# Earlier RMS statistics inside the streamed projection, initial x loads moved to the gpsimd queue, and a k-outer first half of the conv output projection

A Trainium2 kernel in raw Bass for eight cores, reviewed for correctness before it was run.

## The reference

~~~python
import jax, jax.numpy as jnp
from jax import lax
import numpy as np
D_MODEL = 2048
BATCH = 4
SEQ = 4096
DEPTH = 1
POOL_WIDTH = D_MODEL // 2
POOL_WINDOWS = (2, 4, 8, 16)
N_POOL_GROUPS = len(POOL_WINDOWS)
POOL_GROUP = POOL_WIDTH // N_POOL_GROUPS
CONV_WIDTH = D_MODEL // 2
CONV_KERNEL = 31
D_FF = ((8 * D_MODEL // 3 + 255) // 256) * 256
N_BRANCHES = 2
IN_WIDTH = POOL_WIDTH + 2 * CONV_WIDTH + N_BRANCHES * D_MODEL
FFN_RESIDUAL_WEIGHT = 0.5
EPS = 1e-6
kernel_name = "gated_pool_conformer_macaron_block"
def rmsnorm(x, g):
    xf = x.astype(jnp.float32)
    y = xf * lax.rsqrt(jnp.mean(xf * xf, axis=-1, keepdims=True) + EPS)
    return (y * g.astype(jnp.float32)).astype(x.dtype)
def layernorm(x, g, b):
    xf = x.astype(jnp.float32)
    mu = jnp.mean(xf, axis=-1, keepdims=True)
    var = jnp.mean(jnp.square(xf - mu), axis=-1, keepdims=True)
    y = (xf - mu) * lax.rsqrt(var + EPS)
    return (y * g.astype(jnp.float32) + b.astype(jnp.float32)).astype(x.dtype)
def swiglu_ffn(h, w_in, w_out):
    gate, up = jnp.split(h @ w_in, 2, axis=-1)
    return (jax.nn.silu(gate) * up) @ w_out
def causal_multiscale_pool(u):
    S = u.shape[1]
    uf = u.astype(jnp.float32)
    cs = jnp.pad(jnp.cumsum(uf, axis=1), ((0, 0), (1, 0), (0, 0)))
    t = jnp.arange(S)
    outs = []
    for g, w in enumerate(POOL_WINDOWS):
        sl = slice(g * POOL_GROUP, (g + 1) * POOL_GROUP)
        lo = jnp.maximum(t + 1 - w, 0)
        window_sum = cs[:, 1:, sl] - jnp.take(cs[:, :, sl], lo, axis=1)
        count = jnp.minimum(t + 1, w).astype(jnp.float32)[None, :, None]
        outs.append(window_sum / count - uf[..., sl])
    return jnp.stack(outs, axis=2).astype(u.dtype)
def causal_depthwise_conv(u, k, b):
    C = u.shape[-1]
    y = lax.conv_general_dilated(
        u, k.reshape(CONV_KERNEL, 1, C).astype(u.dtype),
        window_strides=(1,), padding=[(CONV_KERNEL - 1, 0)],
        dimension_numbers=("NWC", "WIO", "NWC"), feature_group_count=C)
    return y + b
def mixer_block(h, w_in, b_in, pool_w_grp, pool_scale, pool_w_proj,
                conv_dw, conv_b, conv_ln_g, conv_ln_b, conv_w_proj, w_out):
    B, S, _ = h.shape
    z = h @ w_in + b_in
    u_pool = z[..., :POOL_WIDTH]
    u_conv = z[..., POOL_WIDTH:POOL_WIDTH + 2 * CONV_WIDTH]
    g_logits = z[..., POOL_WIDTH + 2 * CONV_WIDTH:]
    pooled = causal_multiscale_pool(u_pool)
    mixed = jnp.einsum("bsgc,gcd->bsgd", pooled, pool_w_grp).reshape(B, S, POOL_WIDTH)
    a = (mixed * pool_scale) @ pool_w_proj
    glu = u_conv[..., :CONV_WIDTH] * jax.nn.sigmoid(u_conv[..., CONV_WIDTH:])
    c = causal_depthwise_conv(glu, conv_dw, conv_b)
    c = jax.nn.silu(layernorm(c, conv_ln_g, conv_ln_b))
    bb = c @ conv_w_proj
    g_a, g_b = jnp.split(g_logits, N_BRANCHES, axis=-1)
    merged = jax.nn.sigmoid(g_a) * a + jax.nn.sigmoid(g_b) * bb
    return merged @ w_out
def setup_inputs(seed: int = 0) -> dict:
    key = jax.random.key(seed)
    ks = jax.random.split(key, 24)
    f32 = jnp.float32
    def nrm(k, shape, fan_in, scale=1.0):
        return (jax.random.normal(k, shape, f32) * (scale * fan_in ** -0.5)).astype(f32)
    def gain(k, shape):
        return (1.0 + 0.02 * jax.random.normal(k, shape, f32)).astype(f32)
    L = DEPTH
    return {
        "x": jax.random.normal(ks[0], (BATCH, SEQ, D_MODEL), f32),
        "ffn1_norm": gain(ks[1], (L, D_MODEL)),
        "ffn1_w_in": nrm(ks[2], (L, D_MODEL, 2 * D_FF), D_MODEL),
        "ffn1_w_out": nrm(ks[3], (L, D_FF, D_MODEL), D_FF),
        "mix_norm": gain(ks[4], (L, D_MODEL)),
        "w_in": nrm(ks[5], (L, D_MODEL, IN_WIDTH), D_MODEL),
        "b_in": (0.02 * jax.random.normal(ks[6], (L, IN_WIDTH), f32)).astype(f32),
        "pool_w_grp": nrm(ks[7], (L, N_POOL_GROUPS, POOL_GROUP, POOL_GROUP), POOL_GROUP),
        "pool_scale": gain(ks[8], (L, POOL_WIDTH)),
        "pool_w_proj": nrm(ks[9], (L, POOL_WIDTH, D_MODEL), POOL_WIDTH),
        "conv_dw": nrm(ks[10], (L, CONV_KERNEL, CONV_WIDTH), CONV_KERNEL),
        "conv_b": (0.02 * jax.random.normal(ks[11], (L, CONV_WIDTH), f32)).astype(f32),
        "conv_ln_g": gain(ks[12], (L, CONV_WIDTH)),
        "conv_ln_b": (0.02 * jax.random.normal(ks[13], (L, CONV_WIDTH), f32)).astype(f32),
        "conv_w_proj": nrm(ks[14], (L, CONV_WIDTH, D_MODEL), CONV_WIDTH),
        "w_out": nrm(ks[15], (L, D_MODEL, D_MODEL), D_MODEL),
        "ffn2_norm": gain(ks[16], (L, D_MODEL)),
        "ffn2_w_in": nrm(ks[17], (L, D_MODEL, 2 * D_FF), D_MODEL),
        "ffn2_w_out": nrm(ks[18], (L, D_FF, D_MODEL), D_FF),
        "final_norm": gain(ks[19], (D_MODEL,)),
    }
def reference(x, ffn1_norm, ffn1_w_in, ffn1_w_out, mix_norm, w_in, b_in,
              pool_w_grp, pool_scale, pool_w_proj, conv_dw, conv_b, conv_ln_g, conv_ln_b,
              conv_w_proj, w_out, ffn2_norm, ffn2_w_in, ffn2_w_out, final_norm):
    for l in range(DEPTH):
        x = x + FFN_RESIDUAL_WEIGHT * swiglu_ffn(rmsnorm(x, ffn1_norm[l]), ffn1_w_in[l], ffn1_w_out[l])
        x = x + mixer_block(rmsnorm(x, mix_norm[l]), w_in[l], b_in[l],
                            pool_w_grp[l], pool_scale[l], pool_w_proj[l],
                            conv_dw[l], conv_b[l], conv_ln_g[l], conv_ln_b[l],
                            conv_w_proj[l], w_out[l])
        x = x + FFN_RESIDUAL_WEIGHT * swiglu_ffn(rmsnorm(x, ffn2_norm[l]), ffn2_w_in[l], ffn2_w_out[l])
    return rmsnorm(x, final_norm)
~~~

## The kernel before

This version passed the check below.

Parts that the change does not touch are left out, as marked.

~~~python
from contextlib import ExitStack
import numpy as np
import concourse.bass as bass
import concourse.mybir as mybir
from concourse.bass_utils import run_bass_kernel_spmd
F32 = mybir.dt.float32
BF16 = mybir.dt.bfloat16
AF = mybir.ActivationFunctionType
ALU = mybir.AluOpType
D = 2048
DFF = 5632
NKD = D // 128
NKF = DFF // 128
SEQ = 4096
BATCH = 4
TOK_CORE = 2048
T = 1024
HALO = 32
WCOL = T + HALO
NT = TOK_CORE // T
POOLW = 1024
CONVW = 1024
KCONV = 31
INW = POOLW + 2 * CONVW + 2 * D
EPS = 1e-6
RING = 4
NBANK = 8
PE, ACT, DVE, POOL, SP = "tensor", "scalar", "vector", "gpsimd", "sync"
ENGS = (PE, ACT, DVE, POOL, SP)
# ... lines 30 to 32 left out
C_NF = C_N3 + NKD
C_BIN = C_NF + NKD
C_PSC = C_BIN + INW // 128
C_CVB = C_PSC + 8
C_LNG = C_CVB + 8
C_LNB = C_LNG + 8
C_CVK = C_LNB + 8
C_MASK = C_CVK + 8 * KCONV
C_EPS = C_MASK + 1
C_INVC = C_EPS + 1
NCST = C_INVC + 4 * HALO
# ... lines 44 to 49 left out
class Prog:
    def __init__(self, nc, stack, dry=False):
        self.nc = nc
        self.stack = stack
# ... lines 54 to 61 left out
    def newsem(self, key):
        if not self.dry:
            self.sems[key] = self.stack.enter_context(self.nc.semaphore("s_" + str(key)))
        self.cnt[key] = 0
        return key
    def _deps(self, eng, reads, writes):
        need = {}
        def add(tok, raw):
# ... lines 70 to 87 left out
        return out
    def op(self, eng, fn, reads=(), writes=(), semkey=None, incval=1):
        if self.dry:
            return None
        waits = self._deps(eng, reads, writes)
        key = semkey if semkey is not None else eng
        self.cnt[key] += incval
        tok = (key, self.cnt[key], eng)
        sems = self.sems
        sem = sems[key]
        def emit(e, waits=waits, fn=fn, sem=sem, incval=incval):
            for k, v in waits:
                e.wait_ge(sems[k], v)
            fn(e).then_inc(sem, incval)
        self.q[eng].append(emit)
        self.n_ops += 1
# ... lines 104 to 108 left out
        return tok
    def wait_for(self, eng, bufs):
        if self.dry:
            return
        waits = self._deps(eng, bufs, ())
        sems = self.sems
        def emit(e, waits=waits):
# ... lines 116 to 128 left out
THIRDS = [(0, 352), (352, 704), (704, 1056)]
HALVES = [(32, 544), (544, 1056)]
PG = 528
NPG = NKF
class WStream:
    def __init__(self, P, ring):
        self.P = P
        self.ring = ring
# ... lines 137 to 139 left out
        self.early = []
    def get(self, wt, k0, nk, c0, gate=()):
        if self.early:
            return self.early.pop(0)
# ... lines 144 to 150 left out
def emit_program(nc, st, dr):
    P = Prog(nc, st)
    def sb(name, shape, dt):
        return st.enter_context(nc.sbuf_tensor(name, shape, dt))
    H = sb("H", [128, NKD, WCOL], BF16)
    BIG = sb("BIG", [128, NPG * PG], F32)
    SG = sb("SG", [128, 8 * PG], F32)
    CST = sb("CST", [128, NCST], F32)
    ONES = sb("ONES", [128, 128], F32)
    NTMP = 4
    TMP = [sb(f"TMP{i}", [128, WCOL], F32) for i in range(NTMP)]
    RS = sb("RS", [128, WCOL], F32)
    ACC = sb("ACC", [128, WCOL], F32)
    ACC2 = sb("ACC2", [128, WCOL], F32)
    GH = sb("GH", [128, 8, HALO], F32)
    UH = sb("UH", [128, 8, 16], F32)
    ring = [sb(f"ring{i}", [128, 16, 256], BF16) for i in range(RING)]
    banks = [st.enter_context(nc.psum_tensor(f"bank{i}", [128, 512], F32)) for i in range(NBANK)]
    W = WStream(P, ring)
    ACTB = BIG[:].bitcast(BF16).rearrange("p (c w) -> p c w", w=WCOL)
    GC = BIG[:, 0:20 * PG].rearrange("p (c w) -> p c w", w=WCOL)
    SGBF = SG[:].bitcast(BF16).rearrange("p (c w) -> p c w", w=WCOL)
    XS = SG[:].rearrange("p (c w) -> p c w", w=WCOL)
    XHV = H[:].rearrange("p c w -> p (c w)").bitcast(F32).rearrange("p (c w) -> p c w", w=WCOL)
    BIGX = BIG[:].rearrange("p (c w) -> p c w", w=WCOL)
# ... lines 176 to 180 left out
    SEGB = [0, 352, 368, 512, 544, 704, 880, 1024, 1056]
# ... lines 182 to 185 left out
    b_bank = [Buf(f"bank{i}") for i in range(NBANK)]
    def seg(bufs, lo, hi):
        return [b for q, b in enumerate(bufs) if SEGB[q] < hi and SEGB[q + 1] > lo]
    def rsb(lo, hi):
# ... lines 190 to 210 left out
    CNPG = [12, 13, 14, 15, 16, 17, 18, 19]
    CSLOT = [8, 9, 0, 1, 2, 3, 4, 5]
    state = {"bank": 0, "tmp": 0, "pe": 0.0, "tm": (0.0, 0.0)}
    held = set()
    def nbank():
        i = state["bank"]
        while i in held:
# ... lines 218 to 229 left out
        return (i * 528, i * 528 + 512)
    def tlb(t, pieces, i):
        if len(pieces) == 3:
            return b_T[t][2 * i:2 * i + 2]
        return b_T[t][3 * i:3 * i + 3]
    P.op(SP, lambda e: e.dma_start(out=CST[:], in_=dr["cst"]), writes=[b_CST], semkey=P.newsem("cload"), incval=16)
    P.op(DVE, lambda e: e.memset(ONES[:], 1.0), writes=[b_ONES])
    xT, outT = dr["xT"], dr["outT"]
    dx = {k: [Buf(f"{k}_{j}") for j in range(NKD)] for k in ("x2", "x3", "x4")}
    b_out = [Buf(f"out{j}") for j in range(NKD)]
    sem_slot = {}
    def slot_sem(kind, s):
        if (kind, s) not in sem_slot:
            sem_slot[(kind, s)] = P.newsem(f"{kind}{s}")
        return sem_slot[(kind, s)]
    def load(dst, dst_b, src, src_b, key):
        P.op(SP, lambda e: e.dma_start(out=dst, in_=src), reads=src_b, writes=dst_b, semkey=key, incval=16)
    def rows(t, j):
        return t[j * 128:(j + 1) * 128, :]
    def mm_group(dsts, s, kb, nk, nkc, m, rhs, pieces):
        def mm(e):
            ins = None
            for kc in range(nk):
                k = kb + kc
                for (lo, hi), d in zip(pieces, dsts):
                    ins = e.matmul(banks[d][:, 0:hi - lo], ring[s][:, kc, m * 128:(m + 1) * 128], rhs(k)[:, lo:hi],
                                   start=(k == 0), stop=(k == nkc - 1))
            return ins
        return mm
    def proj(wt, nkc, c0, rhs, rb, pieces, stream=False, order=None, mid=None):
        dst = [[nbank() for _ in pieces] for m in range(2)]
        step = sum(max(hi - lo, 60) / 2400.0 + 0.0022 for lo, hi in pieces)
        for kb in range(0, nkc, 16):
            nk = min(16, nkc - kb)
            s = W.get(wt, kb, nk, c0)
            if stream:
                ks = order if order is not None else list(range(nk))
                for q, kc in enumerate(ks):
                    def mm(e, s=s, kc=kc, q=q):
                        ins = None
                        for m in range(2):
                            for (lo, hi), d in zip(pieces, dst[m]):
                                ins = e.matmul(banks[d][:, 0:hi - lo], ring[s][:, kc, m * 128:(m + 1) * 128],
                                               rhs(kc)[:, lo:hi], start=(q == 0), stop=(q == nkc - 1))
                        return ins
                    P.op(PE, mm, reads=[W.bufs[s]] + rb(kc), writes=[b_bank[d] for m in range(2) for d in dst[m]])
                    if mid is not None and q in mid:
                        mid[q](dst)
                state["pe"] += 2 * nk * step
                state["tm"] = (state["pe"], state["pe"])
            else:
                deps = [b for k in range(kb, kb + nk) for b in rb(k)]
                tm = []
                for m in range(2):
                    P.op(PE, mm_group(dst[m], s, kb, nk, nkc, m, rhs, pieces), reads=[W.bufs[s]] + deps,
                         writes=[b_bank[d] for d in dst[m]])
                    state["pe"] += nk * step
                    tm.append(state["pe"])
                state["tm"] = tuple(tm)
        return dst
    def rhs_H(k):
        return H[:, k, :]
    def hb(k):
        return [b_H[k]]
    class Finish:
        def __init__(self, acc, b_acc, n, dst, b_dst, lo0):
            self.acc, self.b_acc, self.n, self.dst, self.b_dst, self.lo0 = acc, b_acc, n, dst, b_dst, lo0
            self.at = []
        def mm(self, lo, hi, bnk, off):
            P.op(PE, lambda e: e.matmul(banks[bnk][:, off:off + hi - lo], ONES[:], self.acc[:, lo:hi],
                                        start=True, stop=True),
                 reads=self.b_acc + [b_ONES], writes=[b_bank[bnk]])
            self.at.append((lo, hi, bnk, off))
        def main(self):
            if self.lo0 == 0:
                pcs = [(0, 512), (512, 1024)]
            else:
                pcs = HALVES
            for lo, hi in pcs:
                self.mm(lo, hi, nbank(), 0)
        def rest(self, bnk):
            if self.lo0 == 0:
                self.mm(1024, 1056, bnk, 352)
        def root(self, p0, p1):
            cuts = [0, 352, 512, 704, 1024, 1056] if self.lo0 == 0 else [32, 288, 544, 800, 1056]
            for lo, hi in zip(cuts, cuts[1:]) if p0 == self.lo0 else ():
                a, z, bnk, off = next(q for q in self.at if q[0] <= lo and hi <= q[1])
                b_d = seg(self.b_dst, lo, hi)
                P.op(ACT, lambda e, lo=lo, hi=hi, bnk=bnk, o=off + lo - a: e.activation(
                    out=self.dst[:, lo:hi], in_=banks[bnk][:, o:o + hi - lo], func=AF.Sqrt, bias=cst(C_EPS),
                    scale=1.0 / self.n), reads=[b_bank[bnk], b_CST], writes=b_d + ([b_bank[bnk]] if off else []))
            for lo, hi in zip(cuts, cuts[1:]):
                if lo < p0 or hi > p1:
                    continue
                b_d = seg(self.b_dst, lo, hi)
                P.op(DVE, lambda e, lo=lo, hi=hi: e.reciprocal(out=self.dst[:, lo:hi], in_=self.dst[:, lo:hi]),
                     reads=b_d, writes=b_d)
    def stats_rs(acc, b_acc, lo):
        f = Finish(acc, b_acc, D, RS, b_RSs, lo)
        return {11: lambda dst: f.main(), 15: lambda dst: f.rest(dst[0][0])}, f.root
    class Stats:
        def __init__(self, acc, b_acc, lo, cg):
            self.acc, self.b_acc, self.lo, self.cg = acc, b_acc, lo, cg
            self.k = 0
            self.first = None
            self.pend = []
        def flush(self):
            lo = self.lo
            n = WCOL - lo
            for t in self.pend:
                if self.k == 0:
                    self.first = t
                else:
                    if self.k == 1:
                        in0, in0b = TMP[self.first][:, 0:n], b_T[self.first]
                    else:
                        in0, in0b = self.acc[:, lo:WCOL], self.b_acc
                    P.op(DVE, lambda e, t=t, in0=in0: e.tensor_tensor(out=self.acc[:, lo:WCOL], in0=in0,
                                                                     in1=TMP[t][:, 0:n], op=ALU.add),
                         reads=in0b + b_T[t], writes=self.b_acc)
                self.k += 1
            self.pend = []
        def feed(self, j, x, xb, h_dve=False):
            lo = self.lo
            n = WCOL - lo
            t = ntmp()
            P.op(ACT, lambda e: e.activation(out=TMP[t][:, 0:n], in_=x[:, lo:WCOL], func=AF.Square),
                 reads=xb, writes=b_T[t])
            if self.cg is not None:
                cg = self.cg + j
                if h_dve:
                    P.op(DVE, lambda e: e.tensor_scalar(out=H[:, j, lo:WCOL], in0=x[:, lo:WCOL], scalar1=cst(cg),
                                                        scalar2=None, op0=ALU.mult),
                         reads=xb + [b_CST], writes=[b_H[j]])
                else:
                    P.op(ACT, lambda e: e.activation(out=H[:, j, lo:WCOL], in_=x[:, lo:WCOL], func=AF.Copy,
                                                     scale=cst(cg)), reads=xb + [b_CST], writes=[b_H[j]])
            self.pend.append(t)
    def ffn_in(w_in, pieces, stats0, hooks):
        for b in range(NKF // 2):
            dg = proj(w_in, NKD, b * 256, rhs_H, hb, pieces, stream=(b == 0), mid=stats0[0] if b == 0 else None)
            ts = [ntmp(), ntmp()]
            if b == 0:
                work = [(m, i) for i in range(len(pieces)) for m in range(2)]
            else:
                work = [(m, i) for m in range(2) for i in range(len(pieces))]
            for m, i in work:
                lo, hi = pieces[i]
                if b == 0 and m == 0:
                    stats0[1](lo, hi)
                a, z = tl(pieces, i)
                t = ts[m]
                tb = tlb(t, pieces, i)
                P.op(DVE, lambda e, t=t, a=a, z=z, lo=lo, hi=hi, d=dg[m][i]: e.tensor_tensor(
                    out=TMP[t][:, a:z], in0=banks[d][:, 0:hi - lo], in1=RS[:, lo:hi], op=ALU.mult),
                    reads=[b_bank[dg[m][i]]] + rsb(lo, hi), writes=tb)
                P.op(ACT, lambda e, t=t, a=a, z=z: e.activation(out=TMP[t][:, a:z], in_=TMP[t][:, a:z], func=AF.Silu),
                     reads=tb, writes=tb)
            du = proj(w_in, NKD, DFF + b * 256, rhs_H, hb, pieces)
            for m in range(2):
                for i in range(len(pieces)):
                    lo, hi = pieces[i]
                    a, z = tl(pieces, i)
                    t = ts[m]
                    tb = tlb(t, pieces, i)
                    P.op(DVE, lambda e, t=t, a=a, z=z, lo=lo, hi=hi, d=du[m][i]: e.tensor_tensor(
                        out=TMP[t][:, a:z], in0=banks[d][:, 0:hi - lo], in1=TMP[t][:, a:z], op=ALU.mult),
                        reads=[b_bank[du[m][i]]] + tb, writes=tb)
                for i in range(len(pieces)):
                    lo, hi = pieces[i]
# ... lines 400 to 403 left out
                    P.op(DVE, lambda e, t=t, a=a, z=z, lo=lo, hi=hi, j=j: e.tensor_tensor(
                        out=ACTB[:, j, lo:hi], in0=TMP[t][:, a:z], in1=RS[:, lo:hi], op=ALU.mult),
                        reads=tb + rsb(lo, hi), writes=[pg[j]])
            if b in hooks:
                hooks[b]()
    def out_stage(wt, nkc, rhs, rb, pieces, scale, home, x_load, x_store, stats, side=None, ahead=4, stream=False):
        lo = pieces[0][0]
        for cb in range(NKD // 2):
            dy = proj(wt, nkc, cb * 256, rhs, rb, pieces, stream=stream and cb == 0)
            stats.flush()
            for m in range(2):
                j = 2 * cb + m
                x, xb, _ = home(j)
                for i, (a, z) in enumerate(pieces):
                    P.op(DVE, lambda e, x=x, a=a, z=z, d=dy[m][i]: e.scalar_tensor_tensor(
                        out=x[:, a:z], in0=banks[d][:, 0:z - a], scalar=scale, in1=x[:, a:z],
                        op0=ALU.mult, op1=ALU.add), reads=[b_bank[dy[m][i]]] + xb, writes=xb)
                stats.feed(j, x, xb)
            for m in range(2):
                x_store(2 * cb + m)
            for m in range(2):
                if 2 * cb + m + ahead < NKD:
                    x_load(2 * cb + m + ahead)
            if side is not None:
                side(cb)
        stats.flush()
    def store_to(name, home, lo=HALO):
        def f(j):
            x, xb, key = home(j)
            P.op(SP, lambda e: e.dma_start(out=rows(dr[name], j)[:, lo:WCOL], in_=x[:, lo:WCOL]), reads=xb,
                 writes=[dx[name][j]], semkey=slot_sem("st_", key), incval=16)
        return f
    def load_from(name, home, lo=HALO):
        def f(j):
            x, xb, key = home(j)
            load(x[:, lo:WCOL], xb, rows(dr[name], j)[:, lo:WCOL], [dx[name][j]], slot_sem("ld_", key))
        return f
    def load_input(ti, home, late=()):
        def f(j):
            x, xb, key = home(j)
            if ti == 0:
                load(x[:, 0:WCOL], xb, xT[j * 128:(j + 1) * 128, 0:WCOL], list(late), slot_sem("ld_", key))
            else:
                c0 = HALO + ti * T
                load(x[:, HALO:WCOL], xb, xT[j * 128:(j + 1) * 128, c0:c0 + T], [], slot_sem("ld_", key))
        return f
    def home4(j):
        s = j % 4
        return XS[:, s, :], xsb(s), f"xs{s}"
    def home2(base):
        def f(j):
            s = base + j % 2
            return XS[:, s, :], xsb(s), f"xs{s}"
        return f
    def home_last(j):
        if 4 <= j < 12:
            c = j - 4
            return XHV[:, c, :], [b_H[2 * c], b_H[2 * c + 1]], f"xh{c}"
        if j < 4:
            x, xb = [(RS[:], b_RSs), (ACC2[:], [b_ACC2]), (TMP[2][:], b_T[2]), (TMP[3][:], b_T[3])][j]
            return x, xb, f"xl{j}"
        s = j % 4
        return XS[:, s, :], xsb(s), f"xs{s}"
    def home_big(j):
        return BIGX[:, j, :], [pg[2 * j], pg[2 * j + 1]], f"xb{j}"
    def home_x2(j):
        if j >= 12:
            return home4(j)
        return BIGX[:, 10 + j, :], [pg[20 + 2 * j], pg[21 + 2 * j]], f"xb{10 + j}"
    def mixer(ti, pieces, stats0):
        first = ti == 0
        lo0 = pieces[0][0]
        cv = {"n": 0, "ready": 0, "t": 0.0}
        state["pe"] = 0.0
        def conv_op():
# ... lines 479 to 485 left out
            if i == 0:
                P.op(DVE, lambda e: e.tensor_scalar(
                    out=c[:, HALO:WCOL], in0=g[:, 2:2 + T], scalar1=cst(C_CVK + j * KCONV), scalar2=cst(C_CVB + j),
                    op0=ALU.mult, op1=ALU.add), reads=gb + [b_CST], writes=cb_)
            else:
                P.op(DVE, lambda e: e.scalar_tensor_tensor(
                    out=c[:, HALO:WCOL], in0=g[:, 2 + i:2 + i + T], scalar=cst(C_CVK + j * KCONV + i),
                    in1=c[:, HALO:WCOL], op0=ALU.mult, op1=ALU.add), reads=gb + cb_ + [b_CST], writes=cb_)
        def until(t):
            while cv["n"] < 2 * KCONV * cv["ready"] and cv["t"] + 1.3 <= t + 0.6:
                conv_op()
                cv["t"] += 1.3
# ... lines 498 to 501 left out
        def sig(b_out, out, d, n, cbias):
            P.op(ACT, lambda e: e.activation(out=out, in_=banks[d][:, 0:n], func=AF.Sigmoid, bias=cst(cbias)),
                 reads=[b_bank[d], b_CST], writes=b_out)
        ld2 = load_from("x2", home_x2, lo0)
        for j in range(12):
            ld2(j)
        ORD = [12, 13, 14, 15] + list(range(12))
        for b in range(4):
            da = proj(dr["w_in"], NKD, POOLW + b * 256, rhs_H, hb, pieces, stream=(b in (0, 2)),
                      order=ORD if b == 2 else None, mid=stats0[0] if b == 0 else None)
            tm = state["tm"]
            if b == 0:
                cv["t"] = state["pe"] + 2.0
                work = [(m, i) for i in range(len(pieces)) for m in range(2)]
            else:
                work = [(m, i) for m in range(2) for i in range(len(pieces))]
            for m, i in work:
                j = 2 * b + m
                lo, hi = pieces[i]
                if b == 0 and m == 0:
                    stats0[1](lo, hi)
                if b < 2:
                    dve(0.66, tm[m])
                    P.op(DVE, lambda e, j=j, lo=lo, hi=hi, d=da[m][i]: e.tensor_tensor(
                        out=GC[:, j, lo:hi], in0=banks[d][:, 0:hi - lo], in1=RS[:, lo:hi], op=ALU.mult),
                        reads=[b_bank[da[m][i]]] + rsb(lo, hi), writes=gcb(j))
                else:
                    P.op(ACT, lambda e, j=j, lo=lo, hi=hi, d=da[m][i]: e.activation(
                        out=GC[:, j, lo:hi], in_=banks[d][:, 0:hi - lo], func=AF.Identity, bias=cst(C_BIN + 8 + j)),
                        reads=[b_bank[da[m][i]], b_CST], writes=gcb(j))
            dg = proj(dr["w_in"], NKD, POOLW + CONVW + b * 256, rhs_H, hb, pieces, stream=(b == 1),
                      order=ORD if b == 1 else None)
            tm = state["tm"]
            def normalise(ks):
                for k in ks:
                    x, xb, _ = home_x2(k)
                    dve(1.28, tm[0] - 13.0)
                    P.op(DVE, lambda e, x=x, k=k: e.scalar_tensor_tensor(
                        out=H[:, k, lo0:WCOL], in0=x[:, lo0:WCOL], scalar=cst(C_N2 + k), in1=RS[:, lo0:WCOL],
                        op0=ALU.mult, op1=ALU.mult), reads=xb + rsb(lo0, WCOL) + [b_CST], writes=[b_H[k]])
            if b == 1:
                normalise(ORD[:10])
            ts = [ntmp(), ntmp()]
            for m in range(2):
                j = 2 * b + m
                for i, (lo, hi) in enumerate(pieces):
                    a, z = tl(pieces, i)
                    tb = tlb(ts[m], pieces, i)
                    if b < 2:
                        dve(0.65, tm[m])
                        P.op(DVE, lambda e, t=ts[m], a=a, z=z, lo=lo, hi=hi, d=dg[m][i]: e.tensor_tensor(
                            out=TMP[t][:, a:z], in0=banks[d][:, 0:hi - lo], in1=RS[:, lo:hi], op=ALU.mult),
                            reads=[b_bank[dg[m][i]]] + rsb(lo, hi), writes=tb)
                        P.op(ACT, lambda e, t=ts[m], a=a, z=z, j=j: e.activation(
                            out=TMP[t][:, a:z], in_=TMP[t][:, a:z], func=AF.Sigmoid, bias=cst(C_BIN + 16 + j)),
                            reads=tb + [b_CST], writes=tb)
                    else:
                        sig(tb, TMP[ts[m]][:, a:z], dg[m][i], hi - lo, C_BIN + 16 + j)
# ... lines 560 to 583 left out
        def pool_windows(gi, t0):
# ... lines 585 to 601 left out
            PL = ACTB[:, 36 + j0:38 + j0, :]
# ... lines 603 to 716 left out
        def square(i, j):
# ... lines 718 to 725 left out
            return t, a, z, tb
        def sumsq(i, at):
            for j in range(8):
                t, a, z, tb = at[j]
# ... lines 730 to 732 left out
        def root_act(i):
            lo, hi = HALVES[i]
            for lo in (lo, lo + 256):
                P.op(ACT, lambda e, lo=lo, o=lo - HALVES[i][0]: e.activation(
                    out=ACC[:, lo:lo + 256], in_=banks[sq[i]][:, o:o + 256], func=AF.Sqrt, bias=cst(C_EPS),
                    scale=1.0 / CONVW), reads=[b_bank[sq[i]], b_CST], writes=seg(b_ACCs, lo, lo + 256))
        def scale(i):
            lo, hi = HALVES[i]
            for q in (lo, lo + 256):
# ... lines 742 to 747 left out
        CNV = [ACTB[:, 12 + j, :] for j in range(4)]
# ... lines 749 to 766 left out
        root_act(0)
        scale(0)
        gate_b(7, 1, dgb)
        sumsq(1, at1)
        silu(0)
        root_act(1)
        scale(1)
        silu(1)
        held.clear()
        def bb_mm(s, cb, i, m):
            lo, hi = HALVES[i]
            d = nbank()
            def mm(e):
                ins = None
                for k in range(8):
                    ins = e.matmul(banks[d][:], ring[s][:, k, m * 128:(m + 1) * 128], CNV[k][:, lo:hi],
                                   start=(k == 0), stop=(k == 7))
                return ins
            P.op(PE, mm, reads=[W.bufs[s]] + [b_cn[k][i] for k in range(8)] + cn_all, writes=[b_bank[d]])
            return d
        def bb_out(cb, i, m, d):
            lo, hi = HALVES[i]
            j = 2 * cb + m
            t = ntmp()
            a, z = tl(HALVES, i)
            tb = tlb(t, HALVES, i)
            P.op(DVE, lambda e: e.tensor_tensor(out=TMP[t][:, a:z], in0=banks[d][:], in1=sgb(j)[:, lo:hi], op=ALU.mult),
                 reads=[b_bank[d]] + sgb_b(j), writes=tb)
            P.op(DVE, lambda e: e.tensor_tensor(out=merged(j)[:, lo:hi], in0=TMP[t][:, a:z], in1=merged(j)[:, lo:hi],
                                                op=ALU.add), reads=tb + [pg[20 + j]], writes=[pg[20 + j]])
        cn_all = [b for q in (0, 1, 2, 3) for b in [pg[12 + q]]] + [b_ACC2] + b_RSs
        for c0 in (0, 4):
            ss = [W.get(dr["conv_w_proj"], 0, 8, (c0 + q) * 256) for q in range(4)]
            order = [(q, i, m) for i in range(2) for q in range(4) for m in range(2)] if c0 == 0 else \
                [(q, i, m) for q in range(4) for m in range(2) for i in range(2)]
            for q, i, m in order:
                bb_out(c0 + q, i, m, bb_mm(ss[q], c0 + q, i, m))
        ld = load_from("x2", home4)
        for j in range(4):
            ld(j)
        sx = Stats(ACC, b_ACC, HALO, C_N3)
        out_stage(dr["w_out"], NKD, merged, lambda k: [pg[20 + k]], HALVES, 1.0, home4, ld, store_to("x3", home4), sx,
                  stream=True)
    def acts(k):
        return ACTB[:, k, :]
    def acts_b(k):
        return [pg[k]]
    def last_out(wt, ti):
        PA, PB = (HALO, 704), (704, WCOL)
        b_x = [[Buf(f"fx{j}_{p}") for p in range(2)] for j in range(NKD)]
        part = [PA, PB]
        cutsA = [(HALO, 368), (368, 704)]
# ... lines 819 to 824 left out
        def add_up():
            for t, lo, hi, ps in pend:
                tb = b_T[t]
                if cnt["n"] == 0:
                    P.op(DVE, lambda e, t=t, lo=lo, hi=hi: e.tensor_copy(out=ACC[:, lo:hi], in_=TMP[t][:, lo:hi]),
                         reads=tb, writes=seg(b_ACCs, lo, hi))
                else:
                    P.op(DVE, lambda e, t=t, lo=lo, hi=hi: e.tensor_tensor(
                        out=ACC[:, lo:hi], in0=ACC[:, lo:hi], in1=TMP[t][:, lo:hi], op=ALU.add),
                        reads=tb + seg(b_ACCs, lo, hi), writes=seg(b_ACCs, lo, hi))
                cnt["n"] += 1
            pend.clear()
# ... lines 837 to 855 left out
        add_up()
        def products(slots, pieces, mid=None):
            dst = [[nbank() for _ in pieces] for m in range(2)]
            for q, (s, kb, nk) in enumerate(slots):
# ... lines 860 to 866 left out
        def fetch(cb):
            return [(W.get(wt, kb, min(16, NKF - kb), cb * 256), kb, min(16, NKF - kb)) for kb in range(0, NKF, 16)]
        def settle(cb, p, dst, pieces):
            for m in range(2):
                j = 2 * cb + m
# ... lines 872 to 875 left out
        def sums(pieces):
# ... lines 877 to 883 left out
            return at
        def finish(p, pieces, at):
            for (lo, hi), d in zip(pieces, at):
                P.op(ACT, lambda e, lo=lo, hi=hi, d=d: e.activation(
                    out=ACC[:, lo:hi], in_=banks[d][:, 0:hi - lo], func=AF.Sqrt, bias=cst(C_EPS), scale=1.0 / D),
                    reads=[b_bank[d], b_CST], writes=seg(b_ACCs, lo, hi))
            for lo, hi in pieces:
                P.op(DVE, lambda e, lo=lo, hi=hi: e.reciprocal(out=ACC[:, lo:hi], in_=ACC[:, lo:hi]),
                     reads=seg(b_ACCs, lo, hi), writes=seg(b_ACCs, lo, hi))
            lo, hi = part[p]
            for j in range(NKD):
                x = home_last(j)[0]
                P.op(DVE, lambda e, x=x, j=j: e.scalar_tensor_tensor(
                    out=x[:, lo:hi], in0=x[:, lo:hi], scalar=cst(C_NF + j), in1=ACC[:, lo:hi],
                    op0=ALU.mult, op1=ALU.mult), reads=[b_x[j][p]] + seg(b_ACCs, lo, hi) + [b_CST], writes=[b_x[j][p]])
                ob = Buf(f"outl{j}_{p}")
                b_last.append(ob)
                P.op(SP, lambda e, x=x, j=j: e.dma_start(
                    out=outT[j * 128:(j + 1) * 128, ti * T + lo - HALO:ti * T + hi - HALO], in_=x[:, lo:hi]),
                    reads=[b_x[j][p]], writes=[ob], semkey=P.newsem(f"sl{j}_{p}"), incval=16)
        b_last = []
        pa = [(HALO, 368), (368, 704)]
        s6 = fetch(6)
        settle(6, 0, products(s6, pa), pa)
        s7 = fetch(7)
        d7 = products(s7, pa)
        settle(7, 0, d7, pa)
        box = []
        d7b = products(s7, [PB], mid=lambda: box.extend(sums(pa)))
        finish(0, pa, box)
        settle(7, 1, d7b, [PB])
        s6 = fetch(6)
        d6b = products(s6, [PB])
        settle(6, 1, d6b, [PB])
        pb = [(704, 880), (880, WCOL)]
        finish(1, pb, sums(pb))
        P.wait_for(SP, b_last + b_out)
    early = [W.get(dr["ffn1_w_in"], 0, NKD, 0)]
    for j in range(NKD):
        load_input(0, home_big, [] if j < 2 else [W.bufs[0]])(j)
    early += [W.get(dr["ffn1_w_in"], 0, NKD, c0, home_big(NKD - 1)[1]) for c0 in (DFF, 256, DFF + 256)]
    W.early = early
    s0 = Stats(ACC2, [b_ACC2], 0, C_N1)
    for j in range(NKD):
        s0.feed(j, *home_big(j)[:2], h_dve=(j % 2 == 0))
        if j % 2 == 1:
            s0.flush()
    s0.flush()
    fin = None
    for ti in range(NT):
        last = ti == NT - 1
        pieces = THIRDS if ti == 0 else HALVES
        lo = pieces[0][0]
        hooks = {}
        if fin is not None:
            hooks[0] = fin[0]
            for q in range(NKD):
                hooks[1 + q] = (lambda q=q, fin=fin: fin[1](q))
        li = load_input(ti, home4, [pg[NKF - 12]])
        def pre(li=li):
            for j in range(4):
                li(j)
        hooks[NKF // 2 - 2] = pre
        ffn_in(dr["ffn1_w_in"], pieces, stats_rs(ACC2, [b_ACC2], lo), hooks)
        sx = Stats(ACC, b_ACC, lo, C_N2)
        out_stage(dr["ffn1_w_out"], NKF, acts, acts_b, pieces, 0.5, home4, li, store_to("x2", home4, lo), sx)
        mixer(ti, pieces, stats_rs(ACC, b_ACC, lo))
        hooks = {}
        st_in = stats_rs(ACC, b_ACC, HALO)
        if not last:
            hx = home2(0)
            l3 = load_from("x3", hx)
            hn = home2(2)
            ln = load_input(ti + 1, hn)
            def pre(l3=l3, ln=ln):
                for j in range(2):
                    l3(j)
                for j in range(2):
                    ln(j)
            hooks[NKF // 2 - 2] = pre
            ffn_in(dr["ffn2_w_in"], HALVES, st_in, hooks)
            sf = Stats(ACC, b_ACC, HALO, None)
            sn = Stats(ACC2, [b_ACC2], HALO, C_N1)
            def side(cb, sn=sn, ln=ln, hn=hn):
                sn.flush()
                for m in range(2):
                    sn.feed(2 * cb + m, *hn(2 * cb + m)[:2])
                for m in range(2):
                    if 2 * cb + m + 2 < NKD:
                        ln(2 * cb + m + 2)
                if cb == 7:
                    sn.flush()
            out_stage(dr["ffn2_w_out"], NKF, acts, acts_b, HALVES, 0.5, hx, l3, store_to("x4", hx), sf, side=side, ahead=2)
            l4 = load_from("x4", home4)
            def fin_a(l4=l4):
                f = Finish(ACC, b_ACC, D, ACC, b_ACC, HALO)
                f.main()
                f.root(HALO, WCOL)
                for j in range(4):
                    l4(j)
            def fin_b(j, ti=ti, l4=l4):
                x, xb, key = home4(j)
                P.op(DVE, lambda e: e.scalar_tensor_tensor(
                    out=x[:, HALO:WCOL], in0=x[:, HALO:WCOL], scalar=cst(C_NF + j), in1=ACC[:, HALO:WCOL],
                    op0=ALU.mult, op1=ALU.mult), reads=xb + b_ACC + [b_CST], writes=xb)
                P.op(SP, lambda e: e.dma_start(out=outT[j * 128:(j + 1) * 128, ti * T:(ti + 1) * T], in_=x[:, HALO:WCOL]),
                     reads=xb, writes=[b_out[j]], semkey=slot_sem("so_", key), incval=16)
                if j + 4 < NKD:
                    l4(j + 4)
            fin = (fin_a, fin_b)
        else:
            l3 = load_from("x3", home_last)
            def pre(l3=l3):
                for j in range(12, NKD):
                    l3(j)
            hooks[NKF // 2 - 2] = pre
            ffn_in(dr["ffn2_w_in"], HALVES, st_in, hooks)
            for j in range(12):
                l3(j)
            last_out(dr["ffn2_w_out"], ti)
    P.emit_all()
    return P
def build_nc():
    nc = bass.Bass("TRN2", target_bir_lowering=False)
    ntok = NT * T
    dr = {}
    def din(name, shape):
        dr[name] = nc.dram_tensor(name, list(shape), F32, kind="ExternalInput").ap()
    def dinw(name, shape):
        k, n = shape
        din(name, (n // 2, k * 2))
    din("xT", (D, HALO + ntok))
    din("cst", (128, NCST))
    dinw("ffn1_w_in", (D, 2 * DFF))
# ... lines 1018 to 1025 left out
    dr["outT"] = nc.dram_tensor("outT", [D, ntok], F32, kind="ExternalOutput").ap()
    for k in ("x2", "x3", "x4"):
        dr[k] = nc.dram_tensor(k, [D, WCOL], F32, kind="Internal").ap()
# ... lines 1029 to 1089 left out
_NC_CACHE = {}
# ... lines 1091 to 1102 left out
~~~

## The change

The change shortens three places where engines wait. The sum-of-squares matmuls, square roots and reciprocals are issued inside the first streamed projection, at step 6 or 11, so that RS is ready before the evacuations need it. The initial x tiles are loaded through the gpsimd queue, right after the first weight block. The first half of the conv projection is reordered to run k outermost over four banks at a time, so that PE can begin as soon as each normalised conv channel block is ready.

~~~diff
--- before.py
+++ after.py
@@ -241,10 +241,10 @@
     def slot_sem(kind, s):
         if (kind, s) not in sem_slot:
             sem_slot[(kind, s)] = P.newsem(f"{kind}{s}")
         return sem_slot[(kind, s)]
-    def load(dst, dst_b, src, src_b, key):
-        P.op(SP, lambda e: e.dma_start(out=dst, in_=src), reads=src_b, writes=dst_b, semkey=key, incval=16)
+    def load(dst, dst_b, src, src_b, key, eng=SP):
+        P.op(eng, lambda e: e.dma_start(out=dst, in_=src), reads=src_b, writes=dst_b, semkey=key, incval=16)
     def rows(t, j):
         return t[j * 128:(j + 1) * 128, :]
     def mm_group(dsts, s, kb, nk, nkc, m, rhs, pieces):
         def mm(e):
@@ -294,8 +294,9 @@
     class Finish:
         def __init__(self, acc, b_acc, n, dst, b_dst, lo0):
             self.acc, self.b_acc, self.n, self.dst, self.b_dst, self.lo0 = acc, b_acc, n, dst, b_dst, lo0
             self.at = []
+            self.cuts = [0, 352, 512, 704, 1024, 1056] if lo0 == 0 else [32, 288, 544, 800, 1056]
         def mm(self, lo, hi, bnk, off):
             P.op(PE, lambda e: e.matmul(banks[bnk][:, off:off + hi - lo], ONES[:], self.acc[:, lo:hi],
                                         start=True, stop=True),
                  reads=self.b_acc + [b_ONES], writes=[b_bank[bnk]])
@@ -306,28 +307,25 @@
             else:
                 pcs = HALVES
             for lo, hi in pcs:
                 self.mm(lo, hi, nbank(), 0)
-        def rest(self, bnk):
+        def rest(self):
             if self.lo0 == 0:
-                self.mm(1024, 1056, bnk, 352)
-        def root(self, p0, p1):
-            cuts = [0, 352, 512, 704, 1024, 1056] if self.lo0 == 0 else [32, 288, 544, 800, 1056]
-            for lo, hi in zip(cuts, cuts[1:]) if p0 == self.lo0 else ():
+                self.mm(1024, 1056, self.at[0][2], 0)
+        def roots(self, tail):
+            for lo, hi in zip(self.cuts, self.cuts[1:]):
+                if (lo >= 1024) != tail:
+                    continue
                 a, z, bnk, off = next(q for q in self.at if q[0] <= lo and hi <= q[1])
                 b_d = seg(self.b_dst, lo, hi)
                 P.op(ACT, lambda e, lo=lo, hi=hi, bnk=bnk, o=off + lo - a: e.activation(
                     out=self.dst[:, lo:hi], in_=banks[bnk][:, o:o + hi - lo], func=AF.Sqrt, bias=cst(C_EPS),
-                    scale=1.0 / self.n), reads=[b_bank[bnk], b_CST], writes=b_d + ([b_bank[bnk]] if off else []))
-            for lo, hi in zip(cuts, cuts[1:]):
-                if lo < p0 or hi > p1:
-                    continue
-                b_d = seg(self.b_dst, lo, hi)
+                    scale=1.0 / self.n), reads=[b_bank[bnk], b_CST], writes=b_d)
                 P.op(DVE, lambda e, lo=lo, hi=hi: e.reciprocal(out=self.dst[:, lo:hi], in_=self.dst[:, lo:hi]),
                      reads=b_d, writes=b_d)
-    def stats_rs(acc, b_acc, lo):
+    def stats_rs(acc, b_acc, lo, q=6):
         f = Finish(acc, b_acc, D, RS, b_RSs, lo)
-        return {11: lambda dst: f.main(), 15: lambda dst: f.rest(dst[0][0])}, f.root
+        return {q: lambda dst: (f.main(), f.roots(False)), q + 3: lambda dst: (f.rest(), f.roots(True))}, None
     class Stats:
         def __init__(self, acc, b_acc, lo, cg):
             self.acc, self.b_acc, self.lo, self.cg = acc, b_acc, lo, cg
             self.k = 0
@@ -374,10 +372,8 @@
             else:
                 work = [(m, i) for m in range(2) for i in range(len(pieces))]
             for m, i in work:
                 lo, hi = pieces[i]
-                if b == 0 and m == 0:
-                    stats0[1](lo, hi)
                 a, z = tl(pieces, i)
                 t = ts[m]
                 tb = tlb(t, pieces, i)
                 P.op(DVE, lambda e, t=t, a=a, z=z, lo=lo, hi=hi, d=dg[m][i]: e.tensor_tensor(
@@ -437,13 +433,13 @@
         def f(j):
             x, xb, key = home(j)
             load(x[:, lo:WCOL], xb, rows(dr[name], j)[:, lo:WCOL], [dx[name][j]], slot_sem("ld_", key))
         return f
-    def load_input(ti, home, late=()):
+    def load_input(ti, home, late=(), eng=SP):
         def f(j):
             x, xb, key = home(j)
             if ti == 0:
-                load(x[:, 0:WCOL], xb, xT[j * 128:(j + 1) * 128, 0:WCOL], list(late), slot_sem("ld_", key))
+                load(x[:, 0:WCOL], xb, xT[j * 128:(j + 1) * 128, 0:WCOL], list(late), slot_sem("lp_" if eng == POOL else "ld_", key), eng)
             else:
                 c0 = HALO + ti * T
                 load(x[:, HALO:WCOL], xb, xT[j * 128:(j + 1) * 128, c0:c0 + T], [], slot_sem("ld_", key))
         return f
@@ -517,10 +513,8 @@
                 work = [(m, i) for m in range(2) for i in range(len(pieces))]
             for m, i in work:
                 j = 2 * b + m
                 lo, hi = pieces[i]
-                if b == 0 and m == 0:
-                    stats0[1](lo, hi)
                 if b < 2:
                     dve(0.66, tm[m])
                     P.op(DVE, lambda e, j=j, lo=lo, hi=hi, d=da[m][i]: e.tensor_tensor(
                         out=GC[:, j, lo:hi], in0=banks[d][:, 0:hi - lo], in1=RS[:, lo:hi], op=ALU.mult),
@@ -798,10 +792,25 @@
         for c0 in (0, 4):
             ss = [W.get(dr["conv_w_proj"], 0, 8, (c0 + q) * 256) for q in range(4)]
             order = [(q, i, m) for i in range(2) for q in range(4) for m in range(2)] if c0 == 0 else \
                 [(q, i, m) for q in range(4) for m in range(2) for i in range(2)]
+            for g in ((0, 1), (2, 3)) if c0 == 0 else ():
+                lo, hi = HALVES[0]
+                qm = [(q, m) for q in g for m in range(2)]
+                ds = [nbank() for _ in qm]
+                for k in range(8):
+                    def mm(e, k=k):
+                        ins = None
+                        for (q, m), d in zip(qm, ds):
+                            ins = e.matmul(banks[d][:], ring[ss[q]][:, k, m * 128:(m + 1) * 128], CNV[k][:, lo:hi],
+                                           start=(k == 0), stop=(k == 7))
+                        return ins
+                    P.op(PE, mm, reads=[W.bufs[ss[q]] for q in g] + [b_cn[k][0]] + b_own[k], writes=[b_bank[d] for d in ds])
+                for (q, m), d in zip(qm, ds):
+                    bb_out(q, 0, m, d)
             for q, i, m in order:
-                bb_out(c0 + q, i, m, bb_mm(ss[q], c0 + q, i, m))
+                if c0 > 0 or i > 0:
+                    bb_out(c0 + q, i, m, bb_mm(ss[q], c0 + q, i, m))
         ld = load_from("x2", home4)
         for j in range(4):
             ld(j)
         sx = Stats(ACC, b_ACC, HALO, C_N3)
@@ -917,13 +926,12 @@
         settle(6, 1, d6b, [PB])
         pb = [(704, 880), (880, WCOL)]
         finish(1, pb, sums(pb))
         P.wait_for(SP, b_last + b_out)
-    early = [W.get(dr["ffn1_w_in"], 0, NKD, 0)]
+    W.early = [W.get(dr["ffn1_w_in"], 0, NKD, 0)]
+    ld0 = load_input(0, home_big, eng=POOL)
     for j in range(NKD):
-        load_input(0, home_big, [] if j < 2 else [W.bufs[0]])(j)
-    early += [W.get(dr["ffn1_w_in"], 0, NKD, c0, home_big(NKD - 1)[1]) for c0 in (DFF, 256, DFF + 256)]
-    W.early = early
+        ld0(j)
     s0 = Stats(ACC2, [b_ACC2], 0, C_N1)
     for j in range(NKD):
         s0.feed(j, *home_big(j)[:2], h_dve=(j % 2 == 0))
         if j % 2 == 1:
@@ -943,9 +951,9 @@
         def pre(li=li):
             for j in range(4):
                 li(j)
         hooks[NKF // 2 - 2] = pre
-        ffn_in(dr["ffn1_w_in"], pieces, stats_rs(ACC2, [b_ACC2], lo), hooks)
+        ffn_in(dr["ffn1_w_in"], pieces, stats_rs(ACC2, [b_ACC2], lo, 11 if ti == 0 else 6), hooks)
         sx = Stats(ACC, b_ACC, lo, C_N2)
         out_stage(dr["ffn1_w_out"], NKF, acts, acts_b, pieces, 0.5, home4, li, store_to("x2", home4, lo), sx)
         mixer(ti, pieces, stats_rs(ACC, b_ACC, lo))
         hooks = {}
@@ -977,9 +985,9 @@
             l4 = load_from("x4", home4)
             def fin_a(l4=l4):
                 f = Finish(ACC, b_ACC, D, ACC, b_ACC, HALO)
                 f.main()
-                f.root(HALO, WCOL)
+                f.roots(False)
                 for j in range(4):
                     l4(j)
             def fin_b(j, ti=ti, l4=l4):
                 x, xb, key = home4(j)
~~~

## The check

The check is the build for the chip, then a run in the instruction-level simulator with its race detector on. The run must end, and the outputs must be finite and agree with the reference within bounds. The ways it can end:

A. it passes
B. a data race: two accesses to the same memory (SBUF, PSUM or DRAM) that nothing orders, a PSUM bank conflict among them
C. a semaphore race: a wait that different increments can meet, or an increment or clear that is not ordered with a wait and can change what the wait sees
D. deadlock or hang: instructions wait on each other for ever, whether the build finds the cycle, the simulator stops, or the run times out
E. NaN or inf turns up in an output or on the way
F. wrong values: finite, but they differ from the reference by more than the check allows
G. a read of memory that was never written or still holds another tile's data, or an access out of bounds
H. the build refuses the kernel: no space, an operand or instruction that the hardware rules do not allow, or a check of the builder such as low-precision accumulation
I. the chip stops the program with an error

## The review, before the run

**Deferred emission in the new conv projection loop (least trusted).** `op` does not run `fn`. It computes waits at once, but `self.q[eng].append(emit)` postpones `fn(e)` until `P.emit_all()`. Any name that `fn` takes from an enclosing scope therefore has its final value when the instruction is built.

The rest of the file respects this. It uses `def mm(e, s=s, kc=kc, q=q)` and `lambda e, lo=lo, hi=hi`, or a helper such as `bb_mm(s, cb, i, m)` whose parameters are fresh per call. In `finish`, `lo, hi = part[p]` is the last assignment, so its late reading is harmless.

The new code is `def mm(e, k=k)` with the body `for (q, m), d in zip(qm, ds)` and `ring[ss[q]]`. Only `k` is bound. `qm`, `ds` and `ss` are locals of `mixer`, and they are reassigned by the second `g` and by `c0 = 4`.

- `lo, hi` end as `HALVES[0]`, which is harmless.
- `ss` from `c0 = 4` probably names the same slots, since four gets over `RING = 4` come round again.
- `qm` ends as `[(2,0),(2,1),(3,0),(3,1)]`, and `ds` as the second group's four banks.

With no bank held (`held.clear()`), let group (0,1) be allotted banks n..n+3 and group (2,3) banks n+4..n+7. The eight PE ops of group (0,1) are emitted as matmuls from `ring[ss[2]]` and `ring[ss[3]]` into n+4..n+7. Their waits were computed for `W.bufs[ss[0]]`, `W.bufs[ss[1]]` and banks n..n+3. Three consequences follow:

1. PE reads ring slots `ss[2]` and `ss[3]` with no wait on the DMAs that fill them for this stage. A wait on the fills of `ss[0]` and `ss[1]` does not cover them. The Trainium skill's page "DMA: Bandwidth & Descriptors" says DMAs on one queue are not ordered in completion, and only the full semaphore count shows that data landed. Earlier PE waits cover only older fills of those slots.
2. PE writes banks n+4..n+7, though the waits were computed for banks n..n+3. The first op of this stage to name those banks is k=0 of the second group, which is later.
3. Banks n..n+3 receive nothing. `bb_out(q, 0, m, d)` for q = 0, 1 then multiplies old PSUM contents, so merged rows 0..3 are wrong over columns 32:544.

The race comes first in time, on the PE reads. The wrong values would appear only in the final comparison.

**Statistics.** With THIRDS, `proj` takes six banks and `main` two, which is exactly eight. `rest` now overwrites columns 0:32 of `self.at[0][2]` after `roots(False)` has queued ACT reads of that bank. Both name `b_bank`, so the write waits. The lookup for (1024, 1056) finds only the third `at` entry. With HALVES no cut starts at 1024 or beyond, so the second hook does nothing. Steps 6+3 and 11+3 lie inside 0..15. Safe.

**Deadlock at step 6.** The ones matmul needs the whole of ACC. That depends on the earlier output stage and its final `stats.flush()`, not on later PE work. Interleaved square roots and reciprocals share some `SEGB` segments, which costs time only. Both `stats0[1]` calls are gone. Safe.

**fin_a.** Both `main` matmuls read ACC before `roots(False)` overwrites it, through `b_ACC`. Safe.

**Initial loads.** These are F32 to F32 into separate `home_big` pages, each with its own `lp_` semaphore used once at 16. `W.early` now holds one entry, popped by the first `get`. The later gets queue behind the x loads, which wait for nothing. About six more semaphores are needed. Safe.

**Not visible.** `b_own` must come from the omitted lines by the `CNV` list. Its use as a read dependency looks right.

Chances: A 4, B 75, C 1, D 2, E 4, F 8, G 4, H 2, I 0.

Forecast: B

## The result

The version failed with a data race.

~~~text
RaceCondition: Single-core race (core 0)
READ(ring2) without proper synchronization with prior op WRITE(ring2) that updates s_ring2 to 448, but this READ only waited on s_ring2 >= 432. The prior op is SDMA packets on SWDGE queue 0 (qPoolDynamic) engines 0,1,2,3,4,5,6,7,8,9,10,11,12,13,14,15 (#126 on engine 0).
Prior Instruction I-34183 :  PL DMACopy out=[dt.bfloat16@ring2_set:[[4096, 128], [1, 2048]]] in=[dt.float32@conv_w_proj_set+524288:[[2048, 128], [1, 2048]]] queue=qPoolDynamic mode=Copy oob_is_err=True cce_op=AluOpType.bypass single_packet=False ant_dge_precooked=False  update:S[s_ring2]+=16
Current Instruction I-9235 :  PE Matmult out=[dt.float32@bank6_set:[[512, 128], [1, 512]]] in=[dt.bfloat16@BIG_set+12704:[[46464, 128], [1, 512]], dt.bfloat16@ring2_set:[[4096, 128], [1, 128]]] start_tensor_calc=True stop_tensor_calc=False tile_size=(128, 128) tile_position=(0, 0) 
~~~

## The repair

A later version passed the same check. Against the failing version:

~~~diff
--- before.py
+++ after.py
@@ -792,19 +792,19 @@
         for c0 in (0, 4):
             ss = [W.get(dr["conv_w_proj"], 0, 8, (c0 + q) * 256) for q in range(4)]
             order = [(q, i, m) for i in range(2) for q in range(4) for m in range(2)] if c0 == 0 else \
                 [(q, i, m) for q in range(4) for m in range(2) for i in range(2)]
             for g in ((0, 1), (2, 3)) if c0 == 0 else ():
                 lo, hi = HALVES[0]
                 qm = [(q, m) for q in g for m in range(2)]
                 ds = [nbank() for _ in qm]
                 for k in range(8):
-                    def mm(e, k=k):
+                    def mm(e, k=k, ss=ss, qm=qm, ds=ds, lo=lo, hi=hi):
                         ins = None
                         for (q, m), d in zip(qm, ds):
                             ins = e.matmul(banks[d][:], ring[ss[q]][:, k, m * 128:(m + 1) * 128], CNV[k][:, lo:hi],
                                            start=(k == 0), stop=(k == 7))
                         return ins
                     P.op(PE, mm, reads=[W.bufs[ss[q]] for q in g] + [b_cn[k][0]] + b_own[k], writes=[b_bank[d] for d in ds])
                 for (q, m), d in zip(qm, ds):
                     bb_out(q, 0, m, d)
             for q, i, m in order:
~~~

## Why

**The fault.** `op` computes the waits when it is called. It then stores `fn` inside `emit`, and `self.q[eng].append(emit)` postpones the call until `P.emit_all()`. The new loop passes `def mm(e, k=k):`, which binds only `k`. Its body reads `qm`, `ds`, `ss`, `lo` and `hi` from `mixer`. By emission time the second trip of `for g in ((0, 1), (2, 3))` has replaced `qm` and `ds`, and `c0 = 4` has replaced `ss`.

The eight PE ops of group (0, 1) therefore carry waits for `W.bufs[ss[0]]`, `W.bufs[ss[1]]` and their own four banks. The matmuls they emit use q = 2 and 3 and the second group's banks.

**How the message comes about.**

- The late write is `conv_w_proj_set+524288`. With `dinw`, one 256-column block takes 128 rows of 2048 elements, which is 262144. The offset is block 2, so this is `W.get(dr["conv_w_proj"], 0, 8, (c0 + q) * 256)` with c0 = 0 and q = 2, and its slot is ring2.
- The read's moving operand is `BIG_set+12704`. 12 × 1056 + 32 = 12704, which is `CNV[0]` from column 32, so k = 0 on `HALVES[0]`. `start_tensor_calc=True` agrees.
- The stationary operand is ring2 at offset 0, so q = 2, m = 0. That is the first pair of the final `qm`, and bank6 is the first entry of the final `ds`.
- The k = 0 op of group (2, 3) reads the same operand, but its `reads` name `W.bufs[ss[2]]`, so it would wait for this fill. The reported matmul waited only for 432, so it belongs to group (0, 1).
- 448 is 28 × 16 and 432 is 27 × 16. PE had seen ring2's 27th fill but not its 28th, the one it reads.

If gets rotate evenly over the four slots, each feed-forward before the second mixer takes 44 + 24 = 68 gets, or 17 per slot. The second mixer follows three of them, so at least 51 fills per slot. The 28th fill therefore places the report in the first mixer, ti = 0.

**The repair.** The changed line is `def mm(e, k=k, ss=ss, qm=qm, ds=ds, lo=lo, hi=hi):`. Defaults are evaluated when the function is defined, so each op emits matmuls on the slots and banks that its `reads` and `writes` name. No wait is added. The instruction is brought into line with the wait it already had, which is a cure and not a silenced check.

`qm=qm` removes the read of ring2 by the wrong group. `ds=ds` sends the results to the group's own banks. `ss=ss` is right on principle, though the report is consistent with both lists naming the same slot for q = 2. `lo=lo` and `hi=hi` change nothing here: the last assignment in the visible lines is `HALVES[0]`, and the reported operand starts at column 32.

The other changes play no part in the report and stay unaltered in the passing version: the earlier statistics, the x loads on the gpsimd queue and the removed early gets.

**Not settled.** The tool output printed here holds one report. One more effect follows from the code but does not appear in it. The first group's banks get no product, so `bb_out` for q = 0 and 1 uses old contents.

## On a chip

Yes: by the code, the four banks of group (0, 1) receive no product whatever the timing, so `bb_out` would merge stale PSUM data for q = 0 and 1. PE could also read ring2 before its data lands, since the Trainium skill's page "DMA: Bandwidth & Descriptors" gives only the full completion count as proof of landing. Neither effect was measured on a chip here.

## The review in hindsight

The forecast was right, in letter and in cause. The deciding step was to note that `op` postpones `fn` while it computes waits at once, and then to list which names the new `mm` binds: "Only `k` is bound." From there the review worked out the final `qm` and compared the emitted operands with the declared `reads`. Its first consequence, PE reading `ss[2]` with no wait on the fill of this stage, is what the tool reported for ring2.

It also separated the harmless late reading of `lo, hi` from the harmful ones, and the reported operand at column 32 bears that out. Ranking the race before the wrong values was sound, because the race detector can stop the run before any output is compared.

Its bank numbers n..n+7 are only partly tested: the report shows one bank, bank6, as the target of the first pair. The effects on stale banks and merged rows remain deductions.

## What to carry to other kernels

Where a builder stores a function and emits it later, check that every name the function reads and the code later reassigns, lists built inside the loop included, is bound at definition, not only the innermost index. The declared reads and writes are evaluated at once and the body later, so the waits can belong to one group of buffers and the instruction to another. Look for this whenever a helper with parameters is replaced by an inline closure in a loop. In a race report, decode the operand offsets back to indices and compare them with the op whose wait was issued.
